# Finer hand-off of sums of squares, column spreading by transpose, and earlier key/query norms and first-unit weight split in the two-layer trunk

A Trainium2 kernel in raw Bass, reviewed for correctness before it was run.

## The reference

~~~python
import math
import jax, jax.numpy as jnp
from jax import lax
import numpy as np
D_MODEL = 1024
BATCH = 1
SEQ = 512
DEPTH = 2
CHUNK = 64
D_MIX = D_MODEL
GDN_HEADS = 4
GDN_HEAD_DIM = 128
GDN_WIDTH = GDN_HEADS * GDN_HEAD_DIM
GDN_CONV = 4
CONV_WIDTH = D_MIX - GDN_WIDTH
CONV_KERNEL = 31
D_FF = 2816
NORM_EPS = 1e-6
Q0 = 0
K0 = Q0 + GDN_WIDTH
V0 = K0 + GDN_WIDTH
Z0 = V0 + GDN_WIDTH
A0 = Z0 + GDN_WIDTH
B0 = A0 + GDN_HEADS
G0 = B0 + GDN_HEADS
IN_COLS = G0 + 2 * CONV_WIDTH
kernel_name = "hybrid_gdn_conformer_conv_macaron"
def rms_norm(x, g):
    xf = x.astype(jnp.float32)
    y = xf * lax.rsqrt(jnp.mean(xf * xf, axis=-1, keepdims=True) + NORM_EPS)
    return (y * g.astype(jnp.float32)).astype(x.dtype)
def layer_norm(x, g, b):
    xf = x.astype(jnp.float32)
    mu = jnp.mean(xf, axis=-1, keepdims=True)
    xc = xf - mu
    y = xc * lax.rsqrt(jnp.mean(xc * xc, axis=-1, keepdims=True) + NORM_EPS)
    return (y * g.astype(jnp.float32) + b.astype(jnp.float32)).astype(x.dtype)
def causal_depthwise_conv(x, w):
    K, C = w.shape
    xp = jnp.pad(x, ((0, 0), (K - 1, 0), (0, 0)))
    return lax.conv_general_dilated(xp, w[:, None, :].astype(x.dtype), window_strides=(1,), padding='VALID',
                                    dimension_numbers=('NWC', 'WIO', 'NWC'), feature_group_count=C)
def swiglu_ffn(x, w_in, w_out):
    h = x @ w_in
    gate, up = h[..., :D_FF], h[..., D_FF:]
    return (jax.nn.silu(gate) * up) @ w_out
def l2_normalize(x):
    return x * lax.rsqrt(jnp.sum(x * x, axis=-1, keepdims=True) + 1e-6)
def chunk_gated_delta_rule(q, k, v, g, beta):
    Bsz, T, H, Dk = q.shape
    Dv = v.shape[-1]
    N = T // CHUNK
    def blocks(t):
        t = t.reshape((Bsz, N, CHUNK, H) + t.shape[3:])
        return jnp.moveaxis(t, 3, 1)
    q, k, v, g, beta = blocks(q), blocks(k), blocks(v), blocks(g), blocks(beta)
    gc = jnp.cumsum(g, axis=-1)
    idx = jnp.arange(CHUNK)
    lower = idx[:, None] >= idx[None, :]
    strict = idx[:, None] > idx[None, :]
    decay = jnp.exp(jnp.where(lower, gc[..., :, None] - gc[..., None, :], -jnp.inf))
    kb = k * beta[..., None]
    a_mat = jnp.where(strict, jnp.einsum('bhncd,bhnsd->bhncs', kb, k) * decay, 0.0)
    rhs = jnp.concatenate([v * beta[..., None], kb * jnp.exp(gc)[..., None]], axis=-1)
    sol = lax.linalg.triangular_solve(a_mat, rhs, left_side=True, lower=True, unit_diagonal=True)
    u, w = sol[..., :Dv], sol[..., Dv:]
    qk = jnp.einsum('bhncd,bhnsd->bhncs', q, k) * decay
    g_last = gc[..., -1]
    q_dec = q * jnp.exp(gc)[..., None]
    k_dec = k * jnp.exp(g_last[..., None] - gc)[..., None]
    xs = tuple(jnp.moveaxis(t, 2, 0) for t in (q_dec, k_dec, u, w, qk, jnp.exp(g_last)))
    def step(S, inp):
        qd, kd, uc, wc, qkc, eg = inp
        v_new = uc - jnp.einsum('bhcd,bhde->bhce', wc, S)
        o = jnp.einsum('bhcd,bhde->bhce', qd, S) + jnp.einsum('bhcs,bhse->bhce', qkc, v_new)
        S = S * eg[..., None, None] + jnp.einsum('bhcd,bhce->bhde', kd, v_new)
        return S, o
    S0 = jnp.zeros((Bsz, H, Dk, Dv), q.dtype)
    _, o = lax.scan(step, S0, xs)
    o = jnp.transpose(o, (1, 0, 3, 2, 4))
    return o.reshape(Bsz, T, H, Dv)
def gated_deltanet_group(h, conv_w, a_log, dt_bias, out_g):
    Bsz, T, _ = h.shape
    qkv = jax.nn.silu(causal_depthwise_conv(h[..., Q0:Z0], conv_w))
    qkv = qkv.astype(jnp.float32).reshape(Bsz, T, 3, GDN_HEADS, GDN_HEAD_DIM)
    q = l2_normalize(qkv[:, :, 0]) * (GDN_HEAD_DIM ** -0.5)
    k = l2_normalize(qkv[:, :, 1])
    v = qkv[:, :, 2]
    a = h[..., A0:B0].astype(jnp.float32)
    b = h[..., B0:G0].astype(jnp.float32)
    g = -jnp.exp(a_log.astype(jnp.float32)) * jax.nn.softplus(a + dt_bias.astype(jnp.float32))
    beta = jax.nn.sigmoid(b)
    o = chunk_gated_delta_rule(q, k, v, g, beta)
    z = h[..., Z0:A0].astype(jnp.float32).reshape(Bsz, T, GDN_HEADS, GDN_HEAD_DIM)
    o = o * lax.rsqrt(jnp.mean(o * o, axis=-1, keepdims=True) + NORM_EPS) * out_g.astype(jnp.float32)
    o = o * jax.nn.silu(z)
    return o.reshape(Bsz, T, GDN_WIDTH).astype(h.dtype)
def conformer_conv_group(h, dw_w, dw_b, ln_g, ln_b):
    glu = h[..., G0:G0 + CONV_WIDTH] * jax.nn.sigmoid(h[..., G0 + CONV_WIDTH:IN_COLS])
    u = causal_depthwise_conv(glu, dw_w) + dw_b
    return jax.nn.silu(layer_norm(u, ln_g, ln_b))
def setup_inputs(seed: int = 0) -> dict:
    key = jax.random.key(seed)
    ks = jax.random.split(key, 24)
    L, D = DEPTH, D_MODEL
    nrm = lambda k, s, fan: jax.random.normal(k, s, jnp.float32) * (fan ** -0.5)
    gain = lambda k, s: 1.0 + 0.05 * jax.random.normal(k, s, jnp.float32)
    dt = jnp.exp(jax.random.uniform(ks[9], (L, GDN_HEADS), jnp.float32, math.log(1e-3), math.log(1e-1)))
    return {
        "x": jax.random.normal(ks[0], (BATCH, SEQ, D), jnp.float32),
        "ffn1_norm_pre": gain(ks[1], (L, D)),
        "ffn1_w_in": nrm(ks[2], (L, D, 2 * D_FF), D),
        "ffn1_w_out": nrm(ks[3], (L, D_FF, D), D_FF),
        "ffn1_norm_post": gain(ks[4], (L, D)),
        "mix_norm_pre": gain(ks[5], (L, D)),
        "mix_w_in": nrm(ks[6], (L, D, IN_COLS), D),
        "gdn_conv_w": nrm(ks[7], (L, GDN_CONV, 3 * GDN_WIDTH), GDN_CONV),
        "gdn_a_log": jnp.log(jax.random.uniform(ks[8], (L, GDN_HEADS), jnp.float32, 1.0, 16.0)),
        "gdn_dt_bias": dt + jnp.log(-jnp.expm1(-dt)),
        "gdn_out_norm": gain(ks[10], (L, GDN_HEAD_DIM)),
        "cm_dw_w": nrm(ks[11], (L, CONV_KERNEL, CONV_WIDTH), CONV_KERNEL),
        "cm_dw_b": 0.02 * jax.random.normal(ks[12], (L, CONV_WIDTH), jnp.float32),
        "cm_ln_g": gain(ks[13], (L, CONV_WIDTH)),
        "cm_ln_b": 0.02 * jax.random.normal(ks[14], (L, CONV_WIDTH), jnp.float32),
        "mix_w_out": nrm(ks[15], (L, D_MIX, D), D_MIX),
        "mix_norm_post": gain(ks[16], (L, D)),
        "ffn2_norm_pre": gain(ks[17], (L, D)),
        "ffn2_w_in": nrm(ks[18], (L, D, 2 * D_FF), D),
        "ffn2_w_out": nrm(ks[19], (L, D_FF, D), D_FF),
        "ffn2_norm_post": gain(ks[20], (L, D)),
        "block_norm": gain(ks[21], (L, D)),
    }
def reference(x, ffn1_norm_pre, ffn1_w_in, ffn1_w_out, ffn1_norm_post, mix_norm_pre, mix_w_in,
              gdn_conv_w, gdn_a_log, gdn_dt_bias, gdn_out_norm, cm_dw_w, cm_dw_b, cm_ln_g, cm_ln_b,
              mix_w_out, mix_norm_post, ffn2_norm_pre, ffn2_w_in, ffn2_w_out, ffn2_norm_post, block_norm):
    for l in range(DEPTH):
        h = swiglu_ffn(rms_norm(x, ffn1_norm_pre[l]), ffn1_w_in[l], ffn1_w_out[l])
        x = x + 0.5 * rms_norm(h, ffn1_norm_post[l])
        h = rms_norm(x, mix_norm_pre[l]) @ mix_w_in[l]
        o_gdn = gated_deltanet_group(h, gdn_conv_w[l], gdn_a_log[l], gdn_dt_bias[l], gdn_out_norm[l])
        o_cm = conformer_conv_group(h, cm_dw_w[l], cm_dw_b[l], cm_ln_g[l], cm_ln_b[l])
        h = jnp.concatenate([o_gdn, o_cm], axis=-1) @ mix_w_out[l]
        x = x + rms_norm(h, mix_norm_post[l])
        h = swiglu_ffn(rms_norm(x, ffn2_norm_pre[l]), ffn2_w_in[l], ffn2_w_out[l])
        x = x + 0.5 * rms_norm(h, ffn2_norm_post[l])
        x = rms_norm(x, block_norm[l])
    return x
_drawn_inputs = setup_inputs
def setup_inputs(seed=0):
    import zlib
    import numpy as np
    out = dict(_drawn_inputs(seed))
    spreads = {}
    factors = {'cm_ln_b': 3.093}
    for name, (base, spread) in spreads.items():
        noise = np.random.default_rng([zlib.crc32(name.encode()), seed]).standard_normal(out[name].shape)
        drawn = base * np.exp(spread * noise) if base else spread * noise
        out[name] = __import__('jax').numpy.asarray(drawn.astype(out[name].dtype))
    for name, factor in factors.items():
        out[name] = (out[name] * factor).astype(out[name].dtype)
    return out
~~~

## The kernel before

This version passed the check below.

Parts that the change does not touch are left out, as marked.

~~~python
from contextlib import ExitStack
import concourse.bass as bass
from concourse import mybir
F32 = mybir.dt.float32
F32R = mybir.dt.float32r
BF16 = mybir.dt.bfloat16
ALU = mybir.AluOpType
ACT = mybir.ActivationFunctionType
AX_X = mybir.AxisListType.X
P = 128
SLOTS = 4
EPS = 1e-6
class Steps:
    def __init__(self, eng, sem):
        self.eng, self.sem, self.n = eng, sem, 0
    def done(self, ins):
        self.n += 1
        ins.then_inc(self.sem, 1)
        return self.n
    def need(self, n):
        self.eng.wait_ge(self.sem, n)
    def link(self, ins):
        self.need(self.done(ins))
def trunk_kernel(nc, x, ffn1_norm_pre, ffn1_w_in, ffn1_w_out, ffn1_norm_post, mix_norm_pre, mix_w_in,
# ... lines 25 to 27 left out
    L, D = ffn1_norm_pre.shape
    T = x.shape[1]
    FF = ffn1_w_out.shape[1]
    H = gdn_a_log.shape[1]
    DH = gdn_out_norm.shape[1]
    GW = H * DH
    GTAPS, CTAPS = gdn_conv_w.shape[1], cm_dw_w.shape[1]
    CW = cm_dw_w.shape[2]
    KD = D // P
    KF = FF // P
    NC = T // P
    CT = CW // P
# ... lines 40 to 42 left out
    IN_U = 2 * KF
    OUT_PARTS = [(0, 8), (8, 7), (15, 7)]
    FFN_U = IN_U + len(OUT_PARTS) * KD
    MIX_IN_U = 2 * CT + 4 * H
    MIX_U = MIX_IN_U + KD
    UNITS = 2 * FFN_U + MIX_U
    UBASE = [0, FFN_U + MIX_U]
    MBASE = FFN_U
    assert UNITS % SLOTS == 0 and FFN_U % SLOTS == 0 and MIX_U % SLOTS == 0
    PER_SLOT = UNITS // SLOTS
    ADDED = range(7, 26)
# ... lines 54 to 56 left out
    NXS, NSQ, NST, NY, NP = 3 * KD, 7 * KD, 7, 3 * KD, 2 * KF
    GAINS = [ffn1_norm_pre, ffn1_norm_post, mix_norm_pre, mix_norm_post, ffn2_norm_pre, ffn2_norm_post,
             block_norm]
    G_F1PRE, G_F1POST, G_MPRE, G_MPOST, G_F2PRE, G_F2POST, G_BLOCK = range(0, 7 * KD, KD)
    C_QKV = 7 * KD
    C_DWB = C_QKV + GTAPS * 3 * H
    C_LNG, C_LNB, C_OUT = C_DWB + CT, C_DWB + 2 * CT, C_DWB + 3 * CT
    ROWS_A = C_OUT + 1
    ROWS_B = CTAPS * CT
    C_DW = ROWS_A
    NCONST = ROWS_A + ROWS_B
    assert ROWS_A <= P and ROWS_B <= P
    base = -(-nc.sbuf_base // 32) * 32
    XT_B = T * 4
# ... lines 71 to 116 left out
    PADC = CTAPS - 1
# ... lines 118 to 121 left out
    QK = at("QK", [P, H, NC, P], F32, o_h + 49664)
# ... lines 123 to 132 left out
    GN = ["ab", "xa", "na", "lnv", "g", "eb", "beta", "egc", "egl", "ekd", "br", "kd", "oeps", "ss",
# ... lines 134 to 140 left out
    PADG = GTAPS - 1
# ... lines 142 to 167 left out
    LEVELS = [1, 2, 4, 8, 16, 32, 64]
# ... lines 169 to 187 left out
    YB = 4
# ... lines 189 to 191 left out
    with ctx:
        def psum(name, shape):
            return ctx.enter_context(nc.psum_tensor(name, shape, F32))
        res = psum("res", [P, 4, T])
        sb = psum("sb", [P, 2, T])
        stat, bc = sb[:, 0, :], sb[:, 1, :]
        pq = psum("pq", [P, 2, T])
        turned = [pq[:, 0, :], pq[:, 1, :], bc[:, :], stat[:, :]]
        def sem(name):
            return ctx.enter_context(nc.semaphore(name))
# ... lines 202 to 204 left out
        hi_full, lo_full, unit_done = sem("hi_full"), sem("lo_full"), sem("unit_done")
        s_load, s_rows, s_heads = sem("s_load"), sem("s_rows"), sem("s_heads")
        s_mask, s_seed, s_cc = sem("s_mask"), sem("s_seed"), sem("s_cc")
        s_rows2, s_heads2 = sem("s_rows2"), sem("s_heads2")
        s_one, x_turned_b = sem("s_one"), sem("x_turned_b")
        S_CC = 4 * L
        s_xturn, s_cturn, s_negA = sem("s_xturn"), sem("s_cturn"), sem("s_negA")
        x_turned, upd_ready = sem("x_turned"), sem("upd_ready")
        x_ready, xh_ready, xs_ready = sem("x_ready"), sem("xh_ready"), sem("xs_ready")
        xsq_ready, ysq_ready, xsum, ysum = sem("xsq_ready"), sem("ysq_ready"), sem("xsum"), sem("ysum")
        block_ready = sem("block_ready")
        ssq_full, root_ready, col_ready, bc_full = sem("ssq_full"), sem("root_ready"), sem("col_ready"), sem("bc_full")
        rs_ready = sem("rs_ready")
        gate_scaled, pair_free, silu_done, h_ready = sem("gate_scaled"), sem("pair_free"), sem("silu_done"), sem("h_ready")
        y_done = sem("y_done")
        dve_step, pair_step = sem("dve_step"), sem("pair_step")
        mix_free = sem("mix_free")
        sig_ready, cv_ready, act_kvqz, gate_hi = sem("sig_ready"), sem("cv_ready"), sem("act_kvqz"), sem("gate_hi")
        u_ready, usum_full, mu_ready, mubc_full, uc_ready, usq_ready, vsum_full, uroot, udiag, uvbc_full, un_ready = [
            sem(n) for n in ("u_ready", "usum_full", "mu_ready", "mubc_full", "uc_ready", "usq_ready", "vsum_full",
                             "uroot", "udiag", "uvbc_full", "un_ready")]
        ui_ready, kd_ready, kdec_ready = sem("ui_ready"), sem("kd_ready"), sem("kdec_ready")
        br_ready, oeps_ready = sem("br_ready"), sem("oeps_ready")
        sums_out = sem("sums_out")
        us_ready, uh_ready, cmix_ready = sem("us_ready"), sem("uh_ready"), sem("cmix_ready")
        wab_ready, abT_full, abT_ready = sem("wab_ready"), sem("abT_full"), sem("abT_ready")
        ab_full, na_ready, ln_ready, g_ready, gc_full, ekd_ready = [
            sem(n) for n in ("ab_full", "na_ready", "ln_ready", "g_ready", "gc_full",
                             "ekd_ready")]
        l2_sq, l2_full, l2_root = sem("l2_sq"), sem("l2_full"), sem("l2_root")
        q2_full = sem("q2_full")
        u_added, sq_added = sem("u_added"), sem("sq_added")
# ... lines 237 to 255 left out
        NXR = 3 * KD
        NYQ = 3 * (KD - 2)
# ... lines 258 to 269 left out
        Z_U = 2 * CT + 3 * H
# ... lines 271 to 276 left out
        def key_bank(h):
            return bc[:, :] if h % 2 else res[:, 1 + h, :]
        def y_bank(m, stage, l):
            return m % 4 if stage == 1 else (first_bank[l][stage] + 2 + m) % 4
        def pre_gain(l):
            return gpre[:, l, :] if l else call[:, 0, G_F1PRE:G_F1PRE + KD]
        HELD = 4
# ... lines 284 to 290 left out
        def load_constants(eng, l, rows_sem, heads_sem):
# ... lines 292 to 298 left out
            for which, r0, src in rows:
                eng.dma_start(crows[r0:r0 + src.shape[0], l, which, :], src).then_inc(rows_sem, 16)
            eng.dma_start(hcall[:, l, 0, :], gdn_a_log[l:l + 1, :].broadcast_to([P, H])).then_inc(heads_sem, 16)
            eng.dma_start(hcall[:, l, 1, :], gdn_dt_bias[l:l + 1, :].broadcast_to([P, H])).then_inc(heads_sem, 16)
            eng.dma_start(wabr[:, l, :, :],
                         mix_w_in[l].rearrange("(k p) c -> p k c", p=P)[:, :, A0:G0]).then_inc(heads_sem, 16)
        @block.sync
        def _(sp):
            for c in range(NC):
                sp.dma_start(xin[:, c, :], x[0, c * P:(c + 1) * P, :]).then_inc(s_load, 16)
            def load(n, slot, src, l):
                sp.wait_ge(lo_full, l * UNITS + n + 1)
                sp.dma_start(raw[:, slot, 0:src.shape[1], :], src).then_inc(raw_full[slot], 16)
            for l in range(L):
                def ffn(f):
# ... lines 314 to 328 left out
                    if f == 1 and l == L - 1:
                        for k in range(KF):
# ... lines 331 to 333 left out
                            if k == KF // 2:
                                sp.wait_ge(h_ready, L * NP)
                                for n, g in enumerate((ffn2_norm_post, block_norm)):
                                    sp.dma_start(grow[:, n, :], g[l:l + 1, :].broadcast_to([P, D])).then_inc(s_gain, 16)
                        return
                    with sp.Fori(0, KD // 4) as i:
# ... lines 340 to 347 left out
                for r in range(MIX_U):
# ... lines 349 to 357 left out
                    if r - SLOTS in ADDED:
                        sp.wait_ge(added[r % SLOTS], 16 * added_count(r - SLOTS, l))
                        sp.dma_start(raw[:, r % SLOTS, :, :], src).then_inc(raw_full[r % SLOTS], 16)
                    else:
                        load(MBASE + r, r % SLOTS, src, l)
                ffn(1)
            for c in range(NC):
                for half in range(2):
                    cols = slice(half * T, (half + 1) * T)
                    sp.wait_ge(row_out_ready, 2 * c + half + 1)
                    sp.dma_start(out[0, c * P:(c + 1) * P, cols], xin[:, c, cols]).then_inc(s_out, 16)
            sp.wait_ge(s_out, 16 * NC * 2)
        @block.gpsimd
        def _(pool):
            pool.memset(ident[:], 0.0).then_inc(s_seed, 1)
            pool.memset(ones[:], 1.0).then_inc(s_seed, 1)
            pool.memset(eps[:], EPS).then_inc(s_seed, 1)
# ... lines 375 to 402 left out
            for l in range(L):
                for n, r in enumerate(ADDED):
                    pool.wait_ge(minus_hi, l * len(ADDED) + n + 1)
                    pool.dma_start(wl[:, r % SLOTS, :, :].bitcast(F32), raw[:, r % SLOTS, :, :],
                                   accum_op=ALU.add).then_inc(added[r % SLOTS], 16)
        @block.tensor
        def _(pe):
            pe.sem_inc(unit_done, SLOTS)
            pe.wait_ge(s_mask, 3)
            pe.wait_ge(s_load, 16 * NC)
            def turn_constants(l, bank):
                pe.wait_ge(s_rows if l == 0 else s_rows2, 16 * 13 * max(l, 1))
                for which, n in ((0, ROWS_A), (1, ROWS_B)):
                    pe.transpose(bank[:, which * P:which * P + n], crows[0:n, l, which, :],
                                 ident[0:n, 0:n]).then_inc(s_cturn, 1)
            for k in range(KD):
                if k == 4:
                    turn_constants(0, pq[:, 0, :])
                if k >= 4:
                    pe.wait_ge(x_turned_b if k % 2 else x_turned, (k - 4) // 2 + 1)
                for c in range(NC):
                    mm = pe.transpose(res[:, k % 4, c * P:(c + 1) * P], xin[:, c, k * P:(k + 1) * P], ident[:])
                mm.then_inc(s_xturn, 1)
            def tile(bank, slot, j, hi, lo, first, last):
                pe.matmul(bank, wh[:, slot, j, :], hi, start=first, stop=False)
                pe.matmul(bank, wh[:, slot, j, :], lo, start=False, stop=False)
                return pe.matmul(bank, wl[:, slot, j, :], hi, start=False, stop=last)
            def token_sums(src, at0=0, first=True, last=True):
                for c in range(NC):
                    mm = pe.matmul(stat[:, at0 + c:at0 + c + 1], src[:, c * P:(c + 1) * P], ones[:, 0:1],
                                   start=first and c == 0, stop=last, skip_group_check=True)
                return mm
            def x_sums(stage, l):
                pe.wait_ge(xsum, xsum_before(l, stage + 1))
                if stage == 0 and l > 0:
                    token_sums(acc[:], 0)
                    token_sums(accb[:], NC, first=False).then_inc(ssq_full, 1)
                else:
                    token_sums(acc[:]).then_inc(ssq_full, 1)
            def y_sums(stage, l):
                pe.wait_ge(ysum, l * NYQ + (stage + 1) * (KD - 2))
                token_sums(acc[:], last=False)
                pe.wait_ge(ysq_ready, l * 3 * KD + (stage + 1) * KD)
                token_sums(sqr[:, (KD - 1) % 2, :], first=False).then_inc(ssq_full, 1)
                idle_products(3)
            def idle_products(n):
                for _ in range(n):
                    pe.matmul(in_bank(4)[:, 0:P], ident[:], ones[:], start=True, stop=True)
            def spread_column(col):
                for c in range(NC):
                    mm = pe.matmul(bc[:, c * P:(c + 1) * P], col[:, c:c + 1].broadcast_to([P, P]), ident[:],
                                   start=True, stop=True)
                return mm
            def spread(q, l):
                pe.wait_ge(col_ready, rows_before(l, q) + 1)
                if q == 1 and l == 0:
                    pe.wait_ge(s_cc, S_CC)
                spread_column(rmix if q == 2 else rcol).then_inc(bc_full, 1)
                if q % 2:
                    idle_products(9)
            def spread_block(l):
                pe.wait_ge(rs_ready, l * 3 + 1)
                pe.wait_ge(col_ready, rows_before(l, 0) + 2)
                spread_column(rblk).then_inc(bc_full, 1)
            def first_units(u0, stage, stat_q, l):
                banks = [in_bank(unit_bank(n, stage, l)) for n in range(4)]
                if stage == 0 and l == 0:
# ... lines 470 to 476 left out
                for k in range(KD if stage or l else 0):
                    pe.wait_ge(xh_ready, l * NXS + stage * KD + k + 1)
                    for n in range(3):
                        if k == 0:
                            pe.wait_ge(lo_full, l * UNITS + (u0 + n + 1 + SLOTS))
                        pe.matmul(banks[n], wh[:, n, k, :], xh[:, k, :], start=k == 0, stop=False)
                        pe.matmul(banks[n], wl[:, n, k, :], xh[:, k, :], start=False, stop=False)
                    pe.wait_ge(xs_ready, l * NXS + stage * KD + k + 1)
# ... lines 485 to 509 left out
            def weights(r, l):
                if r in ADDED:
                    pe.wait_ge(added[r % SLOTS], 16 * added_count(r, l))
                else:
                    pe.wait_ge(lo_full, l * UNITS + (MBASE + r + 1 + SLOTS))
            def in_unit(n, slot, bank, l, r=None):
                if r is None:
                    pe.wait_ge(lo_full, l * UNITS + n + (1 + SLOTS))
# ... lines 518 to 534 left out
            def rows_out(u1):
                at0 = (L - 1) * UNITS + u1 + SLOTS
                for k in range(KF - HELD):
                    pe.wait_ge(lo_full, at0 + k + 1)
                    pe.wait_ge(h_ready, (L - 1) * NP + KF + k + 1)
                    for c in range(NC):
# ... lines 541 to 544 left out
                for c in range(NC):
                    for k in range(KF - HELD, KF):
                        if c == 0:
                            pe.wait_ge(lo_full, at0 + k + 1)
                            pe.wait_ge(h_ready, (L - 1) * NP + KF + k + 1)
                        mm = row_tile(c, k)
# ... lines 551 to 561 left out
            def ffn(f, l):
# ... lines 563 to 577 left out
                with pe.Fori(0, KD // 4) as i:
                    for q in range(4):
# ... lines 580 to 582 left out
                        for part, (k0, nk) in enumerate(OUT_PARTS):
                            n = 3 * q + part
                            pe.wait_ge(lo_full, l * UNITS + i * 12 + (u0 + IN_U + n + 1 + SLOTS))
                            for j in range(nk):
                                k = k0 + j
                                if q == 0 and k == KF - 1:
                                    pe.wait_ge(h_ready, l * NP + (f * KF + KF))
                                mm = tile(in_bank(y_bank(q, stage, l)), n % SLOTS, j, hh[:, k, :], hl[:, k, :], k == 0,
                                          k == KF - 1)
                            mm.then_inc(unit_done, 1)
                y_sums(stage, l)
                spread([1, 5][f], l)
            for l in range(L):
                ffn(0, l)
                first_units(MBASE, 1, 2, l)
                def mixer_units(r0, r1):
                    for r in range(r0, r1):
                        pe.wait_ge(mix_free, l * MIX_IN_U + r - (5 if r < 10 else 3))
                        in_unit(MBASE + r, r % SLOTS, unit_bank(r, 1, l), l, r)
                mixer_units(6, 8)
                pe.wait_ge(wab_ready, l * 2 + 2)
                pe.wait_ge(rs_ready, l * 3 + 2)
                for k in range(KD):
                    pe.matmul(bc[0:4 * H, :], wab[:, k, :], xh[:, k, :], start=k == 0, stop=False)
                    mm = pe.matmul(bc[0:4 * H, :], wab[:, k, :], xl[:, k, :], start=False, stop=k == KD - 1)
                mm.then_inc(abT_full, 1)
                mixer_units(8, 10)
                pe.wait_ge(abT_ready, l + 1)
                pe.wait_ge(s_mask, 3 + 2 * 6 + 4)
                for c in range(NC):
                    mm = pe.matmul(stat[:, 64 + c * 2 * H:64 + (c + 1) * 2 * H], abT[:, c * P:(c + 1) * P],
                                   fold[:], start=True, stop=True)
                mm.then_inc(ab_full, 1)
                mixer_units(10, 14)
                def norms(at0, squares, h):
                    for c in range(NC):
                        n = at0 + h * NC + c
                        mm = pe.matmul(stat[:, n:n + 1], squares[:, h, c * P:(c + 1) * P], ones[:, 0:1], start=True,
                                       stop=True)
                    return mm
                pe.wait_ge(na_ready, l + 1)
                pe.wait_ge(l2_sq, l * 2 * H + H)
                for h in range(H):
                    mm = norms(128, ksqK, h)
                mm.then_inc(l2_full, 1)
                mixer_units(14, 16)
                pe.wait_ge(g_ready, l + 1)
                pe.matmul(stat[:, 96:112], upper[:], gt["g"][:, 0:16], start=True, stop=True)
                pe.matmul(stat[:, 112:128], ones[:], gt["g"][:, 0:16], start=True, stop=True)
                pe.matmul(stat[:, 144:160], lowst[:], gt["g"][:, 0:16], start=True, stop=True).then_inc(gc_full, 1)
                def decays(h):
                    bank = turned[h]
                    if h == 0:
                        pe.wait_ge(s_mask, 3 + 2 * 6 + 2)
                    pe.wait_ge(w_ready, l * H + h + 1)
                    pe.matmul(bank.rearrange("p (c t) -> p c t", c=NC), identb[:],
                              never[:].unsqueeze(1).broadcast_to([P, NC, P]), start=True, stop=False)
                    pe.matmul(bank, lowst[:], Wd[:, h].rearrange("p c t -> p (c t)"), start=False,
                              stop=True).then_inc(e_full, 1)
                mixer_units(16, 18)
                pe.wait_ge(sums_out, l + 1)
                for h in range(H):
                    decays(h)
                mixer_units(18, 20)
                pe.wait_ge(d_exp, l * H + H)
                def q_norms(h):
                    pe.wait_ge(l2_sq, l * 2 * H + H + h + 1)
                    return norms(160, ksqQ, h)
                z_at = [0]
                ZT = (2, 1, 3, 1, 4, 1, 4, 0, 0)
# ... lines 653 to 710 left out
                def q_products(n, g):
                    pe.wait_ge(pm_ready, l * 12 + 2 * n + g + 1)
                    pe.wait_ge(u_upd, l * 14 + 2 * n + g + 1)
                    for j in range(4):
                        i = 4 * g + j
                        mm = pe.matmul(pq[:, g, j * P:(j + 1) * P], Um[:, i // 2, i % 2, :],
                                       pm[:, 2 * i:2 * i + 2, :].rearrange("p c e -> p (c e)"), start=True, stop=True)
                    mm.then_inc(q_full, 1)
                def turn_t(k, g):
                    if k < 6:
                        pe.wait_ge(to_ready, l * 12 + 2 * k + g + 1)
                        for j in range(4):
                            i = 4 * g + j
                            mm = pe.transpose(turn_bank(k, g, l)[:, j * P:(j + 1) * P], Um[:, i // 2, 2 + i % 2, :],
                                              ident[:])
                    else:
                        pe.wait_ge(t_upd, l * 12 + 10 + g + 1)
                        pe.wait_ge(kg_ready, l * H + 2 * g + 1)
                        for j in range(8):
                            h, c = 2 * g + j // 4, j % 4
                            mm = pe.transpose(res[:, h, c * P:(c + 1) * P], Tm[:, h, c, :], ident[:])
                    mm.then_inc(tt_full, 1)
                key_products(0)
                z_tiles(1)
                key_products(1)
                z_tiles(1)
                turn_u(0)
                key_products(2)
                z_tiles(1)
                turn_u(1)
                z_tiles(1)
                key_products(3)
                z_tiles(1)
                q_norms(0)
                q_norms(1)
                turn_t(0, 0)
                p_products(0, 0)
                turn_u(2)
                z_tiles(1)
                q_norms(2)
                turn_u(3)
                z_tiles(2)
                turn_t(0, 1)
                p_products(0, 1)
                for n in range(6):
                    if n == 0:
                        q_norms(3).then_inc(q2_full, 1)
                    if n in (1, 2):
                        scores(2 * n - 2)
# ... lines 760 to 793 left out
                for c in range(NC):
# ... lines 795 to 807 left out
                    if c == NC - 1:
                        pe.wait_ge(u_added, l * (CT - 1) + CT - 1)
                        token_sums(usum[:]).then_inc(usum_full, 1)
                    pe.wait_ge(vn_ready, l * NC + c + 1)
                    if c < NC - 1:
# ... lines 813 to 841 left out
                turn_head(3)
                def mix_tile(m, half, k):
                    hi, lo = (hic, loc) if half else (hig, log)
                    return tile(res[:, m % 4, :], m % SLOTS, half * CT + k, hi[:, k, :], lo[:, k, :],
                                half == 0 and k == 0, half == 1 and k == CT - 1)
                def mix_out(m, half):
                    for k in range(CT):
                        if m == 0 and half:
# ... lines 850 to 886 left out
        def _(act):
# ... lines 888 to 896 left out
            def _slot_count(n, slot):
                return (n - slot) * (16 // SLOTS) + 16
            def root(q, l, part=0):
                act.wait_ge(ssq_full, 6 * l + q + 1)
                act.activation(rsq[:], stat[:, 0:NC], ACT.Sqrt, bias=eps[:, 0:1], scale=1.0 / D).then_inc(root_ready, 1)
            def inputs(stage, gain, u0, l):
                for k in range(KD):
                    if stage == 0 and l == 0:
                        if k == 0:
                            act.wait_ge(s_cc, 1)
                        if k == 4:
                            high(1, 1, 8, l)
                        act.wait_ge(x_turned_b if k % 2 else x_turned, k // 2 + 1)
                    else:
                        act.wait_ge(x_ready, l * NXR + ((stage - 1) * KD + k + 1))
                    act.activation(xh[:, k, :], xt[:, k, :], ACT.Copy, scale=gain[:, k:k + 1]).then_inc(xh_ready, 1)
                if stage == 0 and l == 0:
                    high(2, 2, 8, l)
                    high(3, 3, 8, l)
                two = stage == 0 and l > 0
                for k in range(KD):
                    if k == KD - 2:
                        high(u0 + SLOTS, 0, 8, l)
                    if k > 2:
                        act.wait_ge(xsum, xsum_before(l, stage) + (k - 2) * (2 if two else 1))
                    act.activation(sqr[:, k % 2, :] if k else acc[:], xt[:, k, :], ACT.Square).then_inc(xsq_ready, 1)
                    if two:
                        g = call[:, l - 1, G_BLOCK + k:G_BLOCK + k + 1]
                        act.activation(sqb[:, k % 2, :] if k else accb[:], xt[:, k, :], ACT.Square,
                                       scale=g).then_inc(xsq_ready, 1)
            def row_out(q, n, l):
                act.wait_ge(bc_full, rows_before(l, q) + 1)
                act.activation(rs[:], bc[:, :], ACT.Copy).then_inc(rs_ready, 1)
            def y_square(bank, m, stage, l):
                if m > 2:
                    act.wait_ge(ysum, l * NYQ + (stage * (KD - 2) + m - 2))
                act.activation(sqr[:, m % 2, :] if m else acc[:], res[:, bank, :], ACT.Square).then_inc(ysq_ready, 1)
            def y_scaled(bank, m, gain, l):
                act.activation(yg[:, m, :], res[:, bank, :], ACT.Copy,
                               scale=call[:, l, gain + m:gain + m + 1]).then_inc(y_done, 1)
            def y_last(gain, stage, q, l):
                y_square(y_bank(KD - 1, stage, l), KD - 1, stage, l)
                root(q, l)
                y_scaled(y_bank(KD - 1, stage, l), KD - 1, gain, l)
            def ffn(f, l):
                stage, u0 = 2 * f, UBASE[f]
                if f == 0:
                    if l == 1:
                        act.wait_ge(s_one, L - 1)
                    inputs(0, pre_gain(l), u0, l)
                else:
                    inputs(2, call[:, l, G_F2PRE:G_F2PRE + KD], u0, l)
                high(u0 + 1 + SLOTS, 1, 8, l)
                root([0, 4][f], l)
                high(u0 + 2 + SLOTS, 2, 8, l)
                if f == 0 and l > 0:
                    act.wait_ge(block_ready, l)
                    act.activation(rsq[:], sblk[:], ACT.Sqrt, bias=eps[:, 0:1], scale=1.0 / D).then_inc(root_ready, 1)
                row_out([0, 4][f], 2 * f, l)
                def pair(p, odd, sizes=(8, 8), ahead=0):
                    for half in range(ahead, 2):
                        high(p * 2 + (u0 + 4 + half), 2 * odd + half, sizes[half], l)
                    act.wait_ge(gate_scaled, l * NP + f * KF + p + 1)
                    act.activation(gs[:, odd, :], gs[:, odd, :], ACT.Silu).then_inc(silu_done, 1)
# ... lines 961 to 996 left out
            def odd_tile(k):
                act.wait_ge(s_xturn, k + 1)
                act.activation(xt[:, k, :], res[:, k % 4, :], ACT.Copy).then_inc(x_turned_b, 1)
            odd_tile(1)
            odd_tile(3)
# ... lines 1002 to 1004 left out
            for l in range(L):
# ... lines 1006 to 1011 left out
                def activate(n):
# ... lines 1013 to 1015 left out
                    if n // H != 1:
                        act.wait_ge(act_kvqz, l * 4 * H + n + 1)
                        act.activation((ksqQ if n // H else ksqK)[:, n % H, :], dst, ACT.Square).then_inc(l2_sq, 1)
                def softplus():
                    act.wait_ge(s_heads if l == 0 else s_heads2, 16 * 3 * max(l, 1))
# ... lines 1021 to 1026 left out
                def decay_steps(h):
                    act.wait_ge(g_ready, l + 1)
                    act.wait_ge(l2_full, l + 1)
                    for c in range(NC):
                        n = h * NC + c
# ... lines 1032 to 1044 left out
                for r in range(Z_U):
# ... lines 1046 to 1060 left out
                    if n == 0:
                        act.wait_ge(abT_full, l + 1)
                        act.wait_ge(mix_free, l * MIX_IN_U + 2 * CT + 1)
                        act.activation(abT[:], bc[0:4 * H, :], ACT.Copy).then_inc(abT_ready, 1)
                    if n == 4:
                        softplus()
# ... lines 1067 to 1217 left out
                def u_square(t):
                    act.wait_ge(uc_ready, l * CT + t + 1)
                    act.activation(glu[:, t, PADC:], u[:, t, :], ACT.Square).then_inc(usq_ready, 1)
                gated_high(0)
                gated_high(1)
# ... lines 1223 to 1252 left out
            def row_root(c):
                act.wait_ge(rows_done, c + 1)
                for half in range(2):
                    if half:
                        act.wait_ge(rows_gained, 2 * c + 1)
                    act.activation(spare[:, half * T:(half + 1) * T], row_banks(c)[:, half, :], ACT.Square,
                                   accum_out=yss[:, c, half:half + 1]).then_inc(rows_sq, 1)
                act.wait_ge(rows_sq, 2 * c + 2)
                act.wait_ge(rows_part, c + 1)
                act.activation(yroot[:, c:c + 1], yss[:, c, 1:2], ACT.Sqrt, bias=ypart[:, c:c + 1],
                               scale=4.0 / D).then_inc(rows_root, 1)
            def block_root(c, n):
                act.wait_ge(xrow_ready, n)
                act.activation(spare[:], xrow[:, c, :], ACT.Square, accum_out=xss[:, c:c + 1]).then_inc(xrow_sq, 1)
                act.wait_ge(xrow_sq, n)
                act.activation(xroot[:, c:c + 1], xss[:, c:c + 1], ACT.Sqrt, bias=eps[:, 0:1],
# ... lines 1269 to 1278 left out
        def _(dve):
# ... lines 1280 to 1282 left out
            def even_tile(k):
                dve.wait_ge(s_xturn, k + 1)
                dve.tensor_copy(xt[:, k, :], res[:, k % 4, :]).then_inc(x_turned, 1)
            def constants(l, which, bank):
                n, at0 = ((ROWS_A, 0), (ROWS_B, ROWS_A))[which]
                dve.wait_ge(s_cturn, 2 * l + 2)
                dve.tensor_copy(call[:, l, at0:at0 + n], bank[:, which * P:which * P + n]).then_inc(s_cc, 1)
            def half_gains(l):
                dve.wait_ge(s_cc, 4 * l + 2)
# ... lines 1292 to 1307 left out
            even_tile(6)
            def row(q, l, col):
                dve.wait_ge(root_ready, rows_before(l, q) + 1)
                dve.reciprocal(col[:], rsq[:]).then_inc(col_ready, 1)
            def block_rows(l):
                dve.wait_ge(root_ready, rows_before(l, 0) + 1)
                st.link(dve.reciprocal(rblk[:], rsq[:]))
                st.link(dve.tensor_tensor(sblk[:], stat[:, NC:2 * NC], rblk[:], ALU.mult))
                dve.tensor_tensor(sblk[:], sblk[:], rblk[:], ALU.mult).then_inc(block_ready, 1)
                dve.wait_ge(root_ready, rows_before(l, 0) + 2)
                st.link(dve.reciprocal(rcol[:], rsq[:]))
                dve.tensor_tensor(rcol[:], rcol[:], rblk[:], ALU.mult).then_inc(col_ready, 2)
            def weight_low(n, slot, nk, l):
                dve.wait_ge(hi_full, l * UNITS + n + 1)
                dve.tensor_tensor(wl[:, slot, 0:nk, :], raw[:, slot, 0:nk, :],
                                  wh[:, slot, 0:nk, :].bitcast(F32), ALU.subtract).then_inc(lo_full, 1)
            def y_sum(m, stage, l):
                if 0 < m < KD - 1:
                    n = stage * (KD - 2) + m
                    dve.wait_ge(ysq_ready, l * 3 * KD + stage * KD + m + 1)
                    if m > 1:
                        dve.wait_ge(ysum, l * NYQ + (n - 1))
                    dve.tensor_tensor(acc[:], acc[:], sqr[:, m % 2, :], ALU.add).then_inc(ysum, 1)
            def low(k, stage, gain, l):
                dve.wait_ge(xh_ready, l * NXS + stage * KD + k + 1)
                dve.scalar_tensor_tensor(xl[:, k, :], xt[:, k, :], gain[:, k:k + 1],
                                         xh[:, k, :].bitcast(F32), ALU.mult, ALU.subtract).then_inc(xs_ready, 1)
            def x_sum(stage, u0, l):
                two = stage == 0 and l > 0
                for k in range(1, KD):
                    if k == KD - 1:
                        weight_low(u0 + SLOTS, 0, 8, l)
                    for b, (sums, squares) in enumerate(((acc, sqr), (accb, sqb))[:1 + two]):
                        at0 = xsq_before(l, stage)
                        dve.wait_ge(xsq_ready, at0 + (2 * k + b + 1 if two else k + 1))
                        if k > 1:
                            dve.wait_ge(xsum, xsum_before(l, stage) + (2 * k - 3 + b if two else k - 1))
                        dve.tensor_tensor(sums[:], sums[:], squares[:, k % 2, :], ALU.add).then_inc(xsum, 1)
            def update(k, stage, l):
                n = stage * KD + k
                if k > 1:
                    dve.wait_ge(x_ready, l * NXR + (n - 1))
                if k == KD - 1:
                    dve.wait_ge(y_done, YB + l * NY + n + 1)
                dve.tensor_tensor(upd[:, k % 2, :], yg[:, k, :], bc[:, :], ALU.mult).then_inc(upd_ready, 1)
                dve.wait_ge(upd_ready, l * NXR + n + 1)
                dve.tensor_tensor(xt[:, k, :], xt[:, k, :], upd[:, k % 2, :], ALU.add).then_inc(x_ready, 1)
# ... lines 1355 to 1443 left out
            for l in range(L):
# ... lines 1445 to 1506 left out
                def unit_out(r, dst):
                    dve.wait_ge(unit_done, l * UNITS + (MBASE + r + 1 + SLOTS))
                    bank = z_bank(r - Z_U) if r >= Z_U else in_bank(unit_bank(r, 1, l))
                    dve.tensor_tensor(dst, bank, rs[:], ALU.mult).then_inc(mix_free, 1)
                for t in range(CT):
                    r = 2 * t
# ... lines 1513 to 1532 left out
                def qkv_tap(n, k):
# ... lines 1534 to 1543 left out
                    else:
                        ins.then_inc(cv_ready, 1)
                def qkv(n, first, second, third):
                    qkv_tile(n)
                    qkv_tap(n, 0)
# ... lines 1549 to 1650 left out
                dve.wait_ge(tt_full, l * 14 + 14)
                dve.tensor_copy(Um[:, 2:4].rearrange("p h c t -> p h (c t)"), res[:, 2:4, :]).then_inc(u_upd, 1)
                conv_taps(2)
                SCAN_TAPS = ((8, 3, 2), (5, 3, 1), (3, CT * CTAPS, 0), (0, 0, 0))
# ... lines 1655 to 1665 left out
                for c in range(NC):
# ... lines 1667 to 1679 left out
                    if c:
# ... lines 1681 to 1685 left out
                        dve.wait_ge(oq_ready, l * (NC - 1) + c)
                        dve.tensor_tensor(on[:, :, c, :], oq[:], four(res[:, 3, :]), ALU.add).then_inc(o_free, 1)
                    if c == 2:
                        z_unit(1)
# ... lines 1690 to 1719 left out
                def u_centred(t):
                    dve.tensor_tensor(u[:, t, :], u[:, t, :], bc[:, :], ALU.subtract).then_inc(uc_ready, 1)
                dve.wait_ge(mubc_full, l + 1)
                u_centred(0)
# ... lines 1724 to 1743 left out
                for t in range(CT):
                    dve.tensor_tensor(u[:, t, :], u[:, t, :], bc[:, :], ALU.mult).then_inc(un_ready, 1)
                for t in range(CT):
                    dve.wait_ge(uh_ready, l * CT + t + 1)
# ... lines 1748 to 1804 left out
_INS = ["x", "ffn1_norm_pre", "ffn1_w_in", "ffn1_w_out", "ffn1_norm_post", "mix_norm_pre", "mix_w_in",
        "gdn_conv_w", "gdn_a_log", "gdn_dt_bias", "gdn_out_norm", "cm_dw_w", "cm_dw_b", "cm_ln_g", "cm_ln_b",
        "mix_w_out", "mix_norm_post", "ffn2_norm_pre", "ffn2_w_in", "ffn2_w_out", "ffn2_norm_post", "block_norm"]
def kernel(**inputs):
# ... lines 1809 to 1814 left out
    for name in _INS:
        a = _np.ascontiguousarray(inputs[name])
        arrays[f"in_{name}"] = a
        args.append(nc.dram_tensor(f"in_{name}", a.shape, _mybir.dt.from_np(a.dtype), kind="ExternalInput").ap())
    out = nc.dram_tensor("out_dram", arrays["in_x"].shape, _mybir.dt.float32, kind="ExternalOutput").ap()
# ... lines 1820 to 1823 left out
~~~

## The change

The change shortens waits on the tensor engine's critical path. The last tile of each post-norm is squared in two halves under its own semaphore, so token sums can start on the first half. The per-token scale is spread over partitions by fp32 transposes instead of full matmuls. Key and query norms are issued head by head between mixer units as their squares arrive. In the second layer's first stage, the weight split of the fifth unit moves ahead of most of the squaring.

~~~diff
--- before.py
+++ after.py
@@ -216,8 +216,9 @@
         ssq_full, root_ready, col_ready, bc_full = sem("ssq_full"), sem("root_ready"), sem("col_ready"), sem("bc_full")
         rs_ready = sem("rs_ready")
         gate_scaled, pair_free, silu_done, h_ready = sem("gate_scaled"), sem("pair_free"), sem("silu_done"), sem("h_ready")
         y_done = sem("y_done")
+        ylast_sq = sem("ylast_sq")
         dve_step, pair_step = sem("dve_step"), sem("pair_step")
         mix_free = sem("mix_free")
         sig_ready, cv_ready, act_kvqz, gate_hi = sem("sig_ready"), sem("cv_ready"), sem("act_kvqz"), sem("gate_hi")
         u_ready, usum_full, mu_ready, mubc_full, uc_ready, usq_ready, vsum_full, uroot, udiag, uvbc_full, un_ready = [
@@ -426,13 +427,14 @@
             def tile(bank, slot, j, hi, lo, first, last):
                 pe.matmul(bank, wh[:, slot, j, :], hi, start=first, stop=False)
                 pe.matmul(bank, wh[:, slot, j, :], lo, start=False, stop=False)
                 return pe.matmul(bank, wl[:, slot, j, :], hi, start=False, stop=last)
-            def token_sums(src, at0=0, first=True, last=True):
-                for c in range(NC):
+            def token_sums(src, at0=0, first=True, last=True, chunks=range(NC)):
+                for c in chunks:
                     mm = pe.matmul(stat[:, at0 + c:at0 + c + 1], src[:, c * P:(c + 1) * P], ones[:, 0:1],
                                    start=first and c == 0, stop=last, skip_group_check=True)
                 return mm
+            HALVES = (range(0, NC // 2), range(NC // 2, NC))
             def x_sums(stage, l):
                 pe.wait_ge(xsum, xsum_before(l, stage + 1))
                 if stage == 0 and l > 0:
                     token_sums(acc[:], 0)
@@ -441,18 +443,19 @@
                     token_sums(acc[:]).then_inc(ssq_full, 1)
             def y_sums(stage, l):
                 pe.wait_ge(ysum, l * NYQ + (stage + 1) * (KD - 2))
                 token_sums(acc[:], last=False)
-                pe.wait_ge(ysq_ready, l * 3 * KD + (stage + 1) * KD)
-                token_sums(sqr[:, (KD - 1) % 2, :], first=False).then_inc(ssq_full, 1)
+                for part, chunks in enumerate(HALVES):
+                    pe.wait_ge(ylast_sq, (3 * l + stage) * 2 + part + 1)
+                    mm = token_sums(sqr[:, (KD - 1) % 2, :], first=False, chunks=chunks)
+                mm.then_inc(ssq_full, 1)
                 idle_products(3)
             def idle_products(n):
                 for _ in range(n):
                     pe.matmul(in_bank(4)[:, 0:P], ident[:], ones[:], start=True, stop=True)
             def spread_column(col):
                 for c in range(NC):
-                    mm = pe.matmul(bc[:, c * P:(c + 1) * P], col[:, c:c + 1].broadcast_to([P, P]), ident[:],
-                                   start=True, stop=True)
+                    mm = pe.transpose(bc[:, c * P:(c + 1) * P], col[:, c:c + 1].broadcast_to([P, P]), ident[:])
                 return mm
             def spread(q, l):
                 pe.wait_ge(col_ready, rows_before(l, q) + 1)
                 if q == 1 and l == 0:
@@ -612,21 +615,26 @@
                 for c in range(NC):
                     mm = pe.matmul(stat[:, 64 + c * 2 * H:64 + (c + 1) * 2 * H], abT[:, c * P:(c + 1) * P],
                                    fold[:], start=True, stop=True)
                 mm.then_inc(ab_full, 1)
-                mixer_units(10, 14)
+                mixer_units(10, 13)
                 def norms(at0, squares, h):
                     for c in range(NC):
                         n = at0 + h * NC + c
                         mm = pe.matmul(stat[:, n:n + 1], squares[:, h, c * P:(c + 1) * P], ones[:, 0:1], start=True,
                                        stop=True)
                     return mm
+                def key_norms(h):
+                    pe.wait_ge(l2_sq, l * 2 * H + h + 1)
+                    return norms(128, ksqK, h)
                 pe.wait_ge(na_ready, l + 1)
-                pe.wait_ge(l2_sq, l * 2 * H + H)
-                for h in range(H):
-                    mm = norms(128, ksqK, h)
-                mm.then_inc(l2_full, 1)
-                mixer_units(14, 16)
+                key_norms(0)
+                key_norms(1)
+                mixer_units(13, 14)
+                key_norms(2)
+                mixer_units(14, 15)
+                key_norms(3).then_inc(l2_full, 1)
+                mixer_units(15, 16)
                 pe.wait_ge(g_ready, l + 1)
                 pe.matmul(stat[:, 96:112], upper[:], gt["g"][:, 0:16], start=True, stop=True)
                 pe.matmul(stat[:, 112:128], ones[:], gt["g"][:, 0:16], start=True, stop=True)
                 pe.matmul(stat[:, 144:160], lowst[:], gt["g"][:, 0:16], start=True, stop=True).then_inc(gc_full, 1)
@@ -733,16 +741,16 @@
                 key_products(0)
                 z_tiles(1)
                 key_products(1)
                 z_tiles(1)
+                q_norms(0)
                 turn_u(0)
                 key_products(2)
                 z_tiles(1)
                 turn_u(1)
                 z_tiles(1)
                 key_products(3)
                 z_tiles(1)
-                q_norms(0)
                 q_norms(1)
                 turn_t(0, 0)
                 p_products(0, 0)
                 turn_u(2)
@@ -914,9 +922,9 @@
                     high(2, 2, 8, l)
                     high(3, 3, 8, l)
                 two = stage == 0 and l > 0
                 for k in range(KD):
-                    if k == KD - 2:
+                    if k == (2 if two else KD - 2):
                         high(u0 + SLOTS, 0, 8, l)
                     if k > 2:
                         act.wait_ge(xsum, xsum_before(l, stage) + (k - 2) * (2 if two else 1))
                     act.activation(sqr[:, k % 2, :] if k else acc[:], xt[:, k, :], ACT.Square).then_inc(xsq_ready, 1)
@@ -934,9 +942,13 @@
             def y_scaled(bank, m, gain, l):
                 act.activation(yg[:, m, :], res[:, bank, :], ACT.Copy,
                                scale=call[:, l, gain + m:gain + m + 1]).then_inc(y_done, 1)
             def y_last(gain, stage, q, l):
-                y_square(y_bank(KD - 1, stage, l), KD - 1, stage, l)
+                bank = y_bank(KD - 1, stage, l)
+                act.wait_ge(ysum, l * NYQ + (stage * (KD - 2) + KD - 3))
+                for part in range(2):
+                    half = slice(part * (T // 2), (part + 1) * (T // 2))
+                    act.activation(sqr[:, (KD - 1) % 2, half], res[:, bank, half], ACT.Square).then_inc(ylast_sq, 1)
                 root(q, l)
                 y_scaled(y_bank(KD - 1, stage, l), KD - 1, gain, l)
             def ffn(f, l):
                 stage, u0 = 2 * f, UBASE[f]
@@ -1323,9 +1335,9 @@
                                   wh[:, slot, 0:nk, :].bitcast(F32), ALU.subtract).then_inc(lo_full, 1)
             def y_sum(m, stage, l):
                 if 0 < m < KD - 1:
                     n = stage * (KD - 2) + m
-                    dve.wait_ge(ysq_ready, l * 3 * KD + stage * KD + m + 1)
+                    dve.wait_ge(ysq_ready, (3 * l + stage) * (KD - 1) + m + 1)
                     if m > 1:
                         dve.wait_ge(ysum, l * NYQ + (n - 1))
                     dve.tensor_tensor(acc[:], acc[:], sqr[:, m % 2, :], ALU.add).then_inc(ysum, 1)
             def low(k, stage, gain, l):
@@ -1334,9 +1346,9 @@
                                          xh[:, k, :].bitcast(F32), ALU.mult, ALU.subtract).then_inc(xs_ready, 1)
             def x_sum(stage, u0, l):
                 two = stage == 0 and l > 0
                 for k in range(1, KD):
-                    if k == KD - 1:
+                    if k == (3 if two else KD - 1):
                         weight_low(u0 + SLOTS, 0, 8, l)
                     for b, (sums, squares) in enumerate(((acc, sqr), (accb, sqb))[:1 + two]):
                         at0 = xsq_before(l, stage)
                         dve.wait_ge(xsq_ready, at0 + (2 * k + b + 1 if two else k + 1))
~~~

## The check

The check is the build for the chip, then a run in the instruction-level simulator with its race detector on. The run must end, and the outputs must be finite and agree with the reference within bounds. The ways it can end:

A. it passes
B. a data race: two accesses to the same memory (SBUF, PSUM or DRAM) that nothing orders, a PSUM bank conflict among them
C. a semaphore race: a wait that different increments can meet, or an increment or clear that is not ordered with a wait and can change what the wait sees
D. deadlock or hang: instructions wait on each other for ever, whether the build finds the cycle, the simulator stops, or the run times out
E. NaN or inf turns up in an output or on the way
F. wrong values: finite, but they differ from the reference by more than the check allows
G. a read of memory that was never written or still holds another tile's data, or an access out of bounds
H. the build refuses the kernel: no space, an operand or instruction that the hardware rules do not allow, or a check of the builder such as low-precision accumulation
I. the chip stops the program with an error

## The review, before the run

With these shapes `KD`=8, `NC`=4, `H`=4, `CT`=4 and `L`=2.

**`ysq_ready` / `ylast_sq` counts.** `y_last` no longer calls `y_square`, so `ysq_ready` gets 7 increments per stage. `y_sum` now waits for `(3 * l + stage) * (KD - 1) + m + 1`. For `l`=1, stage 0 the base is 21, which is three stages of 7. `ylast_sq` gets two increments per stage, and PE waits for `(3 * l + stage) * 2 + part + 1`: 1,2; 3,4; 5,6; 7,8; 9,10. The last layer's stage 2 goes through `rows_out`, so nothing after it depends on the base. The mixer must also call `y_last`; its `stage`, `q` and `gain` parameters suggest it does.

**`sqr[:, 1, :]`.** ACT writes columns 0–255, then 256–511. PE reads chunks 0–1 after the first count and chunks 2–3 after the second, so the ranges match. The old guard is kept: `y_square` with m=7 waited for `m - 2` = 5, and the new line waits for `KD - 3` = 5. The next overwrite follows `root`, which waits for `ssq_full`.

PE no longer waits on `ysq_ready`. It still waits for `ysum` of all six adds, and DVE's add at m=6 waited for all seven squares. Reuse of the y banks stays ordered by PE's waits on `y_done` and `xh_ready`, which the change does not touch.

**`stat` accumulation.** With `first=False` neither half sets `start`, so the sums from `acc` survive. `ssq_full` sits on the last matmul of the second half.

**`spread_column`.** Before: `out[m,n]` = sum over k of `col[k]*ident[k,n]` = `col[n]`. The transpose of the broadcast column also gives `col[n]`. The operands are unchanged, PSUM is fp32, and fp32 transposes with `ident` already run on `xin`. A zero-step stationary operand was already accepted. The dtype of the columns is not shown, but they were multiplied with the same fp32 identity.

**Key norms.** `l2_sq` rises once per key head, then once per query head. `key_norms(h)` waits for `l * 2 * H + h + 1`, which is the right count.

- Blocking points: before unit 13 PE needs keys 0 and 1 (units 8, 9) and `na_ready`. Before unit 14 it needs key 2, and before unit 15 key 3. Previously all four were needed before unit 14.
- If conv and activation run one unit per step, the old order allowed a lag of two units, and the new waits tolerate that.
- `na_ready` is now needed with only units up to 12 issued. ACT calls `softplus()` at n == 4, which fits unit 12.
- `stat[:, 64:96]` is protected by `na_ready`. The new norms overwrite only columns 128–143. The later `sums_out` wait fits a reader that follows `gc_full`.
- `decay_steps` waits for `l2_full` explicitly, so a later `l2_full` delays it safely.

**`q_norms(0)`.** It writes `stat[:, 160:164]`. PE has already waited for `d_exp` of all four heads, so the last full-bank user of `stat` is done. Its result already had to survive later turns and products. It adds a wait for query 0's square before `turn_u(0)`; ACT and DVE must get there without `turn_u(0)` or `key_products(2)`.

**Moved weight split.** For `two`, `high(u0 + SLOTS, 0, ...)` moves to k=2 and `weight_low` to k=3.

- ACT's `high` needs unit `u0` finished. That needs every `xh` tile, written in ACT's earlier loop, and every DVE `low`.
- The old code needed the same before square 6, and `x_sum` contains no `low`, so the lows must precede it. PE's `x_sums` must also follow unit `u0`.
- DVE adds for k=1 use squares 3 and 4, issued before `high`. ACT at k=3 needs `xsum` +2, which those adds give. At k=3 DVE needs `hi_full`, which ACT gave at k=2. There is no cycle.
- The order of increments on `hi_full` and `lo_full` is unchanged.

**Numerics.** The sums keep their order, and the transposed spread moves the same values.

Least trust: the moved waits in the PE mixer (`na_ready`, `key_norms(0)`, `q_norms(0)`), because the matching ACT and DVE order is not shown.

A 81%, B 5%, C 1%, D 7%, E 1%, F 2%, G 1%, H 2%, I 0%.

Forecast: A

## The result

The version passed the check. It also gave the right result on a Trainium2 chip.

## Which parts matter

Each of these was run through the same check:

- the change without its part at lines 435 to 446 (from `def x_sums(stage, l):`) of the kernel before: deadlocked ("DeadlockException: Deadlock detected! / simulate(): machine quiescent with 47 timeline(s) still parked — deadlock: /   core 0 I-1818: parked on DeviceAcquire { device: Engine { engine: PE, component: WAIT_STAGE }, role: OTHER, parts: DeviceParts { mask: 65535, mode: 0 } }")
- the change without its part at lines 623 to 737 (from `pe.wait_ge(na_ready, l + 1)`) of the kernel before: deadlocked ("DeadlockException: Deadlock detected! / simulate(): machine quiescent with 53 timeline(s) still parked — deadlock: /   core 0 I-10198: parked on SemWait { wait: SyncWait { sync_type: semaphore, id: 111, ant_name: Some("unit_done"), wait_mode: sem_ge_imm, wait_value: Some(92), wait_reg: None }, receive_overhead_ns: 7 }")
- the change without its part at lines 938 to 1338 (from `y_square(y_bank(KD - 1, stage, l), KD - 1, stage, l)`) of the kernel before: deadlocked ("DeadlockException: Deadlock detected! / simulate(): machine quiescent with 47 timeline(s) still parked — deadlock: /   core 0 I-1818: parked on DeviceAcquire { device: Engine { engine: PE, component: WAIT_STAGE }, role: OTHER, parts: DeviceParts { mask: 65535, mode: 0 } }")

## Why

**The last squares and their counts.** `y_last` no longer raises `ysq_ready`. It raises `ylast_sq` twice per stage, and PE waits for `(3 * l + stage) * 2 + part + 1`. `ysq_ready` therefore rises `KD - 1` = 7 times per stage, which is the base in `(3 * l + stage) * (KD - 1) + m + 1`.

Two runs show that producer and consumer must move together.

- Without the part from `def x_sums(stage, l):`, the old `y_sums` returns. In layer 0, stage 0, PE waits for `ysq_ready` to reach 8, before its `ssq_full` increment. ACT gives 7, passes its two half squares and stops in `root` at `act.wait_ge(ssq_full, 6 * l + q + 1)`. Its eighth `ysq_ready` lies after `root` in ACT's order, so each waits for the other.
- Without the part from `y_square(y_bank(KD - 1, stage, l), KD - 1, stage, l)`, nothing raises `ylast_sq`. PE's first wait for 1 cannot be met, and ACT again sits in `root`.

Both runs deadlocked with the same message, a timeline parked on PE's WAIT_STAGE. That fits a PE stalled at one place, though the message does not name the semaphore.

**The halves of `sqr`.** ACT writes columns 0 to 255 and then 256 to 511. PE reads chunks 0 and 1 after the first count, and chunks 2 and 3 after the second. Before writing, ACT waits for `ysum` at base + 5, so DVE's add of m = 5, which reads the same buffer, is done. A guard one lower would let ACT overwrite that buffer under the add (not run).

**The sums in `stat`.** `start=first and c == 0` is false for both halves because `first=False`. With `first=True`, the first half would set `start`. The PSUM page of the Trainium skill says this clears the bits of the whole bank in the quadrants written, here all four, so that matmul and the later ones would overwrite the sums from `acc` (not run).

**Mixer units and key norms.** The ranges are now (10, 13), (13, 14), (14, 15) and (15, 16), so every unit is issued once. The run without the part from `pe.wait_ge(na_ready, l + 1)` restores `mixer_units(14, 16)`. The shortened `mixer_units(10, 13)` lies earlier, at line 616, and by the line numbers stays. Unit 13 is then never issued.

The deadlock names `unit_done` with wait value 92. `MBASE` is 68 and `SLOTS` is 4, so `unit_out(19, ...)` in layer 0 would wait for 68 + 19 + 1 + 4 = 92. With one unit missing, the count after unit 19 is 4 + 68 + 19 = 91. In PE's order the next unit is finished only after `turn_u(0)`. The message does not say which engine holds the wait of 92, and the lines of `turn_u` are not printed, so the last link of that ring is inference.

This run does not show that the old placement of the norms was at fault. It shows that the two edits belong together.

**`spread_column`.** The transpose of a broadcast column puts `col[n]` in column n, as the product with `ident` did. The simulator and the chip both accepted the values.

**Not settled.** No run isolates the transpose, the earlier `q_norms(0)` or the moved weight split. The run that reverts `weight_low` also removes the `ylast_sq` increments and stops in layer 0, before `two` is ever true. For these three, the pass as a whole is the evidence.

## On a chip

A simulator pass alone leaves open whether silicon treats the fp32 transpose of a zero-step broadcast column as the simulator does. The reported right result on a Trainium2 chip closes that for this kernel; it does not cover other shapes, and how often it was run is not shown.

## The review in hindsight

The forecast was right. The step that decided it was the count: "`ysq_ready` gets 7 increments per stage", set against the new base of 21 for layer 1 and the two `ylast_sq` increments per stage. The two runs that split this pair deadlocked, as that count implies.

The wait on `KD - 3` and the bits in `stat` were also closed by lines of code. The key norm counts were worked out correctly, with each blocking point placed before its unit.

The place named as deserving least trust, the moved waits in the PE mixer, held. Doubt there was fair, since the matching ACT and DVE order is not printed.

One check was missing. The review never stated that the new `mixer_units` ranges cover units 10 to 15 without a gap. The run with that part left out makes a gap at unit 13 and deadlocks on `unit_done`, so this check mattered as much as the waits between the calls.

## What to carry to other kernels

When an increment moves to a new semaphore, recount the old one in every wait that uses it, including the per-stage base, and change the consumer in the same edit; here either half alone deadlocked. When a range of work units is split to slip other work between, check that the pieces still cover every unit once, because later waits count units and do not name them. When an accumulation is cut into pieces, check that no later piece sets the start flag, since on this chip it clears the bits of a whole bank in the 32-partition quadrants it writes.
